# A change to a kernel

A Trainium2 kernel in Tile for eight cores. Each change is traced through the code before it is run; then its result is given, and at the end why.

## The inputs

From the reference program:

~~~python
D_MODEL = 1024
BATCH = 1
SEQ = 1024
DEPTH = 1
N_HEADS = 8
HEAD_DK = 128
HEAD_DV = 128
KEY_DIM = N_HEADS * HEAD_DK
VAL_DIM = N_HEADS * HEAD_DV
QKV_CONV = 4
CHUNK = 64
SC_DIM = D_MODEL
SC_CONV = 3
N_GROUPS = 4
EXPERTS_PER_GROUP = 8
N_EXPERTS = N_GROUPS * EXPERTS_PER_GROUP
TOP_K = 2
D_EXPERT = 512
MOE_BLOCK = 128
N_MOD = 6
EPS = 1e-6
IN_WIDTHS = (2 * KEY_DIM + VAL_DIM, VAL_DIM, N_HEADS, N_HEADS, SC_DIM, SC_DIM, SC_DIM, D_MODEL, D_MODEL)
IN_TOTAL = 2 * KEY_DIM + 2 * VAL_DIM + 2 * N_HEADS + 3 * SC_DIM + 2 * D_MODEL
kernel_name = "hybrid_gdn_shortconv_hmoe_adaln"
_drawn_inputs = setup_float32
def setup_float32(seed: int = 0) -> dict:
    key = jax.random.key(0)
    ks = jax.random.split(key, 32)
    f32 = jnp.float32
    L, D = DEPTH, D_MODEL
    def nrm(k, shape, fan_in, gain=1.0):
        return gain * (fan_in ** -0.5) * jax.random.normal(k, shape, f32)
    def gain_init(k, shape):
        return 1.0 + 0.02 * jax.random.normal(k, shape, f32)
    dt = jnp.exp(jax.random.uniform(ks[8], (L, N_HEADS), f32, float(np.log(1e-3)), float(np.log(1e-1))))
    return {
        "x": jax.random.normal(ks[0], (BATCH, SEQ, D), f32),
        "c": jax.random.normal(ks[1], (BATCH, D), f32),
        "w_ada": nrm(ks[2], (L, D, N_MOD * D), D, 0.5),
        "b_ada": 0.02 * jax.random.normal(ks[3], (L, N_MOD * D), f32),
        "norm1_g": gain_init(ks[4], (L, D)),
        "w_in": nrm(ks[5], (L, D, IN_TOTAL), D),
        "conv_qkv_w": nrm(ks[6], (L, QKV_CONV, 2 * KEY_DIM + VAL_DIM), QKV_CONV),
        "a_log": jnp.log(jax.random.uniform(ks[7], (L, N_HEADS), f32, 1.0, 16.0)),
        "dt_bias": dt + jnp.log(-jnp.expm1(-dt)),
        "onorm_g": gain_init(ks[9], (L, HEAD_DV)),
        "w_proj_a": nrm(ks[10], (L, VAL_DIM, D), VAL_DIM),
        "conv_sc_w": nrm(ks[11], (L, SC_CONV, SC_DIM), SC_CONV),
        "w_proj_b": nrm(ks[12], (L, SC_DIM, D), SC_DIM),
        "w_out": nrm(ks[13], (L, D, D), D),
        "norm2_g": gain_init(ks[14], (L, D)),
        "w_group": nrm(ks[15], (L, D, N_GROUPS), D),
        "b_group": 0.01 * jax.random.normal(ks[16], (L, N_GROUPS), f32),
        "w_expert": nrm(ks[17], (L, D, N_EXPERTS), D),
        "b_expert": 0.01 * jax.random.normal(ks[18], (L, N_EXPERTS), f32),
        "w1": nrm(ks[19], (L, N_EXPERTS, D, D_EXPERT), D),
        "w3": nrm(ks[20], (L, N_EXPERTS, D, D_EXPERT), D),
        "w2": nrm(ks[21], (L, N_EXPERTS, D_EXPERT, D), D_EXPERT),
        "normf_g": gain_init(ks[22], (D,)),
    }
def setup_float32(seed=0):
    import zlib
    import numpy as np
    out = dict(_drawn_inputs(seed))
    spreads = {}
    factors = {'norm1_g': 5.88,
     'onorm_g': 64.0,
     'norm2_g': 27.997,
     'b_group': 64.0,
     'b_expert': 64.0,
     'normf_g': 7.878}
    for name, (base, spread) in spreads.items():
        noise = np.random.default_rng([zlib.crc32(name.encode()), seed]).standard_normal(out[name].shape)
        drawn = base * np.exp(spread * noise) if base else spread * noise
        out[name] = __import__('jax').numpy.asarray(drawn.astype(out[name].dtype))
    for name, factor in factors.items():
        out[name] = (out[name] * factor).astype(out[name].dtype)
    return out
def setup_inputs():
    return {k: jnp.asarray(v).astype(jnp.bfloat16) for k, v in setup_float32(0).items()}
~~~

## The kernel

This version passes the check below. Parts that the changes do not touch are left out, as marked.

~~~python
import concourse.bass as bass
from concourse import mybir
from concourse.libnrt import PhysicalAddress, get_dma_mask_from_physical, logical_to_physical_core_id
F32 = mybir.dt.float32
BF = mybir.dt.bfloat16
I32 = mybir.dt.int32
F16 = mybir.dt.float16
I16 = mybir.dt.int16
U32 = mybir.dt.uint32
ACT = mybir.ActivationFunctionType
ALU = mybir.AluOpType
AX = mybir.AxisListType
GROUPS = [list(range(8))]
EPS = 1e-6
DBG = None
def input_shard_spec():
    ax = ("core_a", "core_b", "hbm")
    return {
        "w1": (None, ax, None, None),
        "w3": (None, ax, None, None),
        "w2": (None, ax, None, None),
    }
def kernel(tc, ins, outs):
    nc = tc.nc
    V, S, G, T, Y = nc.vector, nc.scalar, nc.gpsimd, nc.tensor, nc.sync
    out = outs[0]
    pid = nc.partition_id()
    def dbg(name, ap):
        if DBG is not None:
            d = nc.dram_tensor("dbg_" + name, list(ap.shape), ap.dtype)
            DBG[name] = "dbg_" + name
            Y.dma_start(out=d[:], in_=ap)
    from contextlib import ExitStack
    def after(inst, trig):
        tc.add_manual_dep(
            inst.ins,
            trig.ins.name,
            mybir.DependencyInfo(mybir.DependencyClass.Sync, mybir.DependencyReason.DATA),
            reason="let the exchange take the DMA queue first",
        )
    def order(b, a):
        tc.add_manual_dep(
            b.ins,
            a.ins.name,
            mybir.DependencyInfo(mybir.DependencyClass.NoSync, mybir.DependencyReason.DATA),
            reason="keep one activation table set per run of instructions",
        )
    def exchange(dst, src, rearrange=None, repeat=None, stream=None, behind=None):
        kw = {"rearrange": rearrange} if rearrange else {"repeat": repeat}
        with tc.collective(replica_groups=GROUPS, shared_outs=[dst], sems=1, stream=stream) as cc:
            (recv,) = cc.sems
            inc = cc.remote_dma_broadcast_einops(dst, src, remote_sem=recv, **kw)
            trig = cc.last_trigger
            if behind is not None:
                order(trig, behind)
            cc.wait_inc(recv, inc, acquire=[dst])
        return trig
    with ExitStack() as ctx:
        con = ctx.enter_context(tc.sbuf_pool(name="con", bufs=1))
        per = ctx.enter_context(tc.sbuf_pool(name="per", bufs=1))
        ps = ctx.enter_context(tc.psum_pool(name="ps", bufs=1))
        NB = {"g": 5, "f": 3}
        def bank(t="g"):
            return ps.tile([128, 512], F32, tag=t, name="bk" + t, bufs=NB[t])
        def bankh(t="g"):
            return ps.tile([128, 1024], BF, tag=t, name="bh" + t, bufs=NB[t])
# ... lines 67 to 70 left out
        HN = [slice(0, 512), slice(512, 1024)]
# ... lines 72 to 74 left out
        fa = filA.__enter__()
# ... lines 76 to 78 left out
        st = startc.__enter__()
        st0c = tc.sbuf_pool(name="st0", bufs=1)
        st0 = st0c.__enter__()
        R = con.tile([88, 128], BF, name="R")
        Rc = con.tile([8, 128], BF, name="Rc")
# ... lines 84 to 87 left out
        S.dma_start(out=Rc[:], in_=rows(ins["c"][:, :]))
        wada = st0.tile([128, 8, 2, 128], BF, name="wada")
        for s in range(2):
            Y.dma_start(out=wada[:, :, s, :], in_=wadav[:, :, bass.ds(pid * 128 + s * 1024, 128)])
        xr = st0.tile([128, 8, 1024], BF, name="xr")
# ... lines 93 to 95 left out
        S.dma_start(out=R[0:8, :], in_=rows(ins["c"][:, :]))
        S.dma_start(out=R[8:16, :], in_=rows(ins["norm1_g"][:, :]))
        S.dma_start(out=R[24:72, :], in_=rows(ins["b_ada"][:, :]))
        S.dma_start(out=R[16:24, :], in_=rows(ins["norm2_g"][:, :]))
        S.dma_start(out=R[87:88, :], in_=ins["onorm_g"][:, :])
        identB = con.tile([128, 128], BF, name="identB")
# ... lines 102 to 106 left out
        identF = con.tile([128, 128], F32, name="identF")
        G.memset(identF[:], 1.0)
        G.affine_select(out=identF[:], in_=identF[:], compare_op=ALU.is_equal, fill=0.0, base=0, pattern=[[1, 128]], channel_multiplier=-1)
        zero = con.tile([128, 512], BF, name="zero")
        V.memset(zero[:], 0.0)
        onesF = con.tile([128, 128], F32, name="onesF")
        V.memset(onesF[:], 1.0)
        eps = con.tile([128, 2], F32, name="eps")
# ... lines 115 to 118 left out
        cact = con.tile([128, 8], F32, name="cact")
        i_cact = S.activation(cact[:], cTp[:, 0:8], ACT.Silu)
        chl = con.tile([128, 8, 2], BF, name="chl")
# ... lines 122 to 124 left out
        def busy(n, t, behind):
            b_ = bank(t)
            for i in range(n):
                i_ = T.matmul(b_[:], lhsT=zero[:, 0:128], rhs=zero[:, 0:512], start=True, stop=True)
                behind(i_)
            return i_
        def modpart(wt, n, nm, t, stream=None):
            mp = bank(t)
            for s in range(n):
                for k in range(8):
                    i_ = T.matmul(mp[:, s * 2 : s * 2 + 2], lhsT=wt[:, k, s, :], rhs=chl[:, k, :], start=(k == 0), stop=(k == 7))
            last["mod"] = i_
            mine = con.tile([128, n], F32, name="mine" + nm)
            last["mine"] = V.tensor_reduce(mine[:], mp[:, 0 : 2 * n].rearrange("p (s t) -> p s t", t=2), axis=AX.X, op=ALU.add)
            every = con.tile([128, 8, n], F32, name="every" + nm)
            return every, exchange(every[:], mine[:], repeat="R p f -> S p R f", stream=stream)
        Wraw = {1: st.tile([128, 8, 128], BF, name="Wraw1")}
        ldw = lambda s: Y.dma_start(out=Wraw[s][:], in_=winv[:, :, bass.ds(pid * 128 + offs[s], 128)])
        ev1, trig1 = modpart(wada, 2, "a", "g")
        after(ldw(1), last["mine"])
        Wraw[0] = st.tile([128, 8, 128], BF, name="Wraw0")
        for s in range(2, 7):
            Wraw[s] = fa.tile([128, 8, 128], BF, name="Wraw%d" % s)
        for j in range(4, 8, 2):
            after(Y.dma_start(out=xr[:, j : j + 2, :], in_=ins["x"][0][j * 128 : (j + 2) * 128, :].rearrange("(a p) f -> p a f", p=128)), trig1)
        wba16 = st.tile([128, 8, 16], BF, name="wba16")
        after(Y.dma_start(out=wba16[:], in_=winv[:, :, 4096:4112]), trig1)
        after(ldw(0), trig1)
        hd8 = con.tile([128, 2, 8], BF, name="hd8")
        after(Y.dma_start(out=hd8[:, 0, :], in_=ins["a_log"][0].partition_broadcast(128)), trig1)
        after(Y.dma_start(out=hd8[:, 1, :], in_=ins["dt_bias"][0].partition_broadcast(128)), trig1)
        for s in (2, 3, 6, 5, 4):
            after(ldw(s), trig1)
        wad2 = st.tile([128, 8, 4, 128], BF, name="wad2")
        for s in range(4):
            after(Y.dma_start(out=wad2[:, :, s, :], in_=wadav[:, :, bass.ds(pid * 128 + (s + 2) * 1024, 128)]), trig1)
        wge = con.tile([128, 8, 40], BF, name="wge")
        G.memset(wge[:, :, 4:8], 0.0)
        after(Y.dma_start(out=wge[:, :, 0:4], in_=ins["w_group"][0].rearrange("(k p) c -> p k c", p=128)), trig1)
        after(Y.dma_start(out=wge[:, :, 8:40], in_=ins["w_expert"][0].rearrange("(k p) c -> p k c", p=128)), trig1)
        bge = con.tile([128, 40], BF, name="bge")
        G.memset(bge[:, 4:8], -3.0e38)
        after(Y.dma_start(out=bge[:, 0:4], in_=ins["b_group"][0].partition_broadcast(128)), trig1)
        after(Y.dma_start(out=bge[:, 8:40], in_=ins["b_expert"][0].partition_broadcast(128)), trig1)
        gfc = con.tile([128, 512], BF, name="gfc")
        for c in range(2):
            after(Y.dma_start(out=gfc[c * 64 : c * 64 + 64, :], in_=ins["normf_g"][c * 512 : c * 512 + 512].partition_broadcast(64)), trig1)
        Hd = nc.dram_tensor("Hd", [1024, 1024], BF)
        Md = nc.dram_tensor("Md", [2, 1024], F32)
        Zd = [nc.dram_tensor("Zd%d" % n, [1152, 512], BF) for n in range(2)]
        for n in range(2):
            after(Y.dma_start(out=Zd[n][:, :].rearrange("(p r) f -> p r f", p=128), in_=zero[:].unsqueeze(1).to_broadcast([128, 9, 512])), trig1)
        Wgs = {}
        for gsel in (1, 0):
            for qt in range(4):
                Wg = fb.tile([128, 8, 256], BF, name="Wg", tag="Wg", bufs=8)
# ... lines 181 to 183 left out
        xT = fa.tile([128, 8, 1024], BF, name="xT")
        def make_xT(n, jp, behind=None):
            for kp in range(4):
# ... lines 187 to 191 left out
                c0 = n * 512 + jp * 256
                i_ = (V.tensor_copy if kp % 2 else S.copy)(xT[:, 2 * kp : 2 * kp + 2, c0 : c0 + 256], tp[:, 0:512].rearrange("p (a f) -> p a f", a=2))
                if kp % 2 == 0:
                    last["xev"] = i_
# ... lines 196 to 200 left out
        RT = con.tile([128, 88], F32, name="RT")
        V.tensor_copy(RT[:], cp[:, 0:88])
        make_xT(0, 0)
        sh1 = con.tile([128, 8], F32, name="sh1")
        a1 = con.tile([128, 8], F32, name="a1")
# ... lines 206 to 208 left out
        sh1h = con.tile([128, 8, 2], BF, name="sh1h")
# ... lines 210 to 212 left out
        for s in (1, 0):
            W16[s] = st.tile([128, 8, 128], F16, name="W16%d" % s)
# ... lines 215 to 217 left out
        wbaF = con.tile([128, 8, 2], BF, name="wbaF")
        V.tensor_copy(wbaF[:, :, 0], wba16[:, :, bass.ds(pid, 1)].rearrange("p a b -> p (a b)"))
        V.tensor_copy(wbaF[:, :, 1], wba16[:, :, bass.ds(pid + 8, 1)].rearrange("p a b -> p (a b)"))
        wbas = con.tile([128, 8, 2], F32, name="wbas")
        V.tensor_tensor(wbas[:], wbaF[:], a1[:].unsqueeze(2).to_broadcast([128, 8, 2]), op=ALU.mult)
        wbah = con.tile([128, 8, 4], BF, name="wbah")
        V.tensor_copy(wbah[:, :, 0:2], wbas[:])
        V.tensor_tensor(wbah[:, :, 2:4], wbas[:], wbah[:, :, 0:2], op=ALU.subtract)
        def hilo(s, eng=None):
            Wh = fa.tile([128, 8, 128], BF, name="Wh", tag="Wh", bufs=2)
            Wl = fa.tile([128, 8, 128], BF, name="Wl", tag="Wl", bufs=2)
            if eng is V:
                for k in range(8):
                    V.tensor_scalar(Wh[:, k, :], Wraw[s][:, k, :], a1[:, k : k + 1], None, op0=ALU.mult)
                    V.scalar_tensor_tensor(Wl[:, k, :], Wraw[s][:, k, :], a1[:, k : k + 1], Wh[:, k, :], op0=ALU.mult, op1=ALU.subtract)
                return Wh, Wl
            if eng is not None:
                Wt = (fa if s == 6 else st).tile([128, 8, 128], F32, name="Wt", tag="hf", bufs=1)
                i_ = eng.tensor_tensor(Wt[:], Wraw[s][:], bc8(a1[:]), op=ALU.mult)
                if "gB" in last:
                    order(i_, last["gB"])
            for k in range(8):
                i_ = S.activation(Wh[:, k, :], Wraw[s][:, k, :], ACT.Copy, scale=a1[:, k : k + 1])
                order(i_, le[5])
                if eng is None:
                    V.scalar_tensor_tensor(Wl[:, k, :], Wraw[s][:, k, :], a1[:, k : k + 1], Wh[:, k, :], op0=ALU.mult, op1=ALU.subtract)
            if eng is not None:
                eng.tensor_tensor(Wl[:], Wt[:], Wh[:], op=ALU.subtract)
            return Wh, Wl
        rb = fa.tile([128, 1024], F32, name="rb")
        ssx = con.tile([128, 8], F32, name="ssx")
# ... lines 249 to 251 left out
        def LE(*a, **k):
            i_ = S.activation(*a, **k)
            order(i_, pre)
            le.append(i_)
        def pe(insts):
            for i_ in insts:
                order(i_, last["pe"])
            last["pe"] = insts[-1]
        def proj16(s, n, t):
            b = bank(t)
            pe([T.matmul(b[:], lhsT=W16[s][:, k, :], rhs=xT[:, k, HN[n]], start=(k == 0), stop=(k == 7)) for k in range(8)])
            return b
        bp = bank()
        def ba_cols(js):
            pe([T.matmul(bp[:, j * 4 : j * 4 + 4], lhsT=xT[:, k, j * 128 : (j + 1) * 128], rhs=wbah[:, k, :], start=(k == 0), stop=(k == 7)) for j in js for k in range(8)])
        def c7_cols(s):
            pe([T.matmul(bp[:, 40 + s * 2 : 42 + s * 2], lhsT=Wraw[s][:, k, :], rhs=sh1h[:, k, :], start=(k == 0), stop=(k == 7)) for k in range(8)])
        def squares(js, behind):
            for j in js:
                xq = st0.tile([128, 1024], BF, name="xq", tag="xq", bufs=1)
                i_ = S.activation(xq[:], xr[:, j, :], ACT.Square, accum_out=ssx[:, j : j + 1])
                order(i_, i_cact)
                if behind is not None:
                    order(i_, behind)
        def row_rms(n):
            dg = st0.tile([128, 4, 128], F32, name="dg", tag="dg", bufs=2)
            G.tensor_tensor(dg[:], bcm(identF[:], 4), bcn(ssx[:, n * 4 : n * 4 + 4], 4), op=ALU.mult)
            pb_ = bank()
            pe([T.matmul(pb_[:], lhsT=onesF[:], rhs=fl2(dg[:]), start=True, stop=True)])
            LE(rb[:, HN[n]], pb_[:], ACT.Ln, bias=eps[:, 0:1], scale=1.0 / 1024)
            LE(rb[:, HN[n]], rb[:, HN[n]], ACT.Exp, scale=-0.5)
# ... lines 283 to 293 left out
        shB = st0.tile([128, 16, 128], BF, name="shB")
# ... lines 295 to 305 left out
        def rsq(dst, src, scale, b=None):
            a_ = S.activation(dst, src, ACT.Ln, bias=eps[:, 0:1] if b is None else b, scale=scale)
            return a_, S.activation(dst, dst, ACT.Exp, scale=-0.5)
        rx = con.tile([128, 8], F32, name="rx")
# ... lines 310 to 312 left out
        c7 = con.tile([128, 7], F32, name="c7")
        def const7(ss, t):
            cw = bank(t)
            for s in ss:
                for k in range(8):
                    T.matmul(cw[:, s * 2 : s * 2 + 2], lhsT=Wraw[s][:, k, :], rhs=sh1h[:, k, :], start=(k == 0), stop=(k == 7))
            for s in ss:
                V.tensor_reduce(c7[:, s : s + 1], cw[:, s * 2 : s * 2 + 2], axis=AX.X, op=ALU.add)
        def proj2(WW, n, t):
            b = bank(t)
            for k in range(8):
                for i in range(2):
                    T.matmul(b[:], lhsT=WW[i][:, k, :], rhs=xT[:, k, HN[n]], start=(k == 0 and i == 0), stop=(k == 7 and i == 1))
            return b
        qkv = {}
        def conv_begin(s, pool):
            yt = pool.tile([128, 1028], F32, name="yt", tag="yt", bufs=2)
            acc = pool.tile([128, 1024], F32, name="acc", tag="acc", bufs=2)
            negc = con.tile([128, 2], F32, name="negc%d" % s)
            V.tensor_scalar(yt[:, 0:3], onesF[:, 0:3], c7[:, s : s + 1], -1.0, op0=ALU.mult, op1=ALU.mult)
            w4 = RT[:, 72 + 4 * s : 76 + 4 * s]
            V.tensor_reduce(negc[:, 0:1], w4, axis=AX.X, op=ALU.add)
            V.tensor_tensor(negc[:, 1:2], negc[:, 0:1], c7[:, s : s + 1], op=ALU.mult)
            qkv[s] = gper.tile([128, 1024], F32, name="qkv%d" % s)
            return yt, acc, negc, w4
        def conv_in(n, bk, cs):
            V.tensor_tensor(cs[0][:, 3 + n * 512 : 3 + (n + 1) * 512], bk[:], rb[:, HN[n]], op=ALU.mult)
        def conv_half(s, n, cs):
            yt, acc, negc, w4 = cs
            S.activation(acc[:, HN[n]], yt[:, 3 + n * 512 : 515 + n * 512], ACT.Copy, scale=w4[:, 3:4])
            for t in (2, 1, 0):
                c_ = V.scalar_tensor_tensor(acc[:, HN[n]], yt[:, t + n * 512 : t + n * 512 + 512], w4[:, t : t + 1], acc[:, HN[n]], op0=ALU.mult, op1=ALU.add)
            i_ = S.activation(qkv[s][:, HN[n]], acc[:, HN[n]], ACT.Silu, bias=negc[:, 1:2])
            last["qconv"] = c_
            for l_ in le:
                order(i_, l_)
        V.tensor_reduce(c7[:, 0:2], bp[:, 40:44].rearrange("p (s t) -> p s t", t=2), axis=AX.X, op=ALU.add)
        ba = con.tile([128, 8, 4], F32, name="ba")
        V.tensor_copy(ba[:].rearrange("p a b -> p (a b)"), bp[:, 0:32])
        cba = con.tile([128, 2], F32, name="cba")
        V.tensor_copy(cba[:], bp[:, 36:38])
        st0c.__exit__(None, None, None)
        st1c = tc.sbuf_pool(name="st1", bufs=1)
        st1 = st1c.__enter__()
        cs1 = conv_begin(1, st1)
        cs0 = conv_begin(0, st1)
        bl = con.tile([128, 2, 8], F32, name="bl")
# ... lines 360 to 362 left out
        hdF = con.tile([128, 2], F32, name="hdF")
        V.tensor_copy(hdF[:, 0:1], hd8[:, 0, bass.ds(pid, 1)])
        V.tensor_copy(hdF[:, 1:2], hd8[:, 1, bass.ds(pid, 1)])
        nb0 = con.tile([128, 1], F32, name="nb0")
        V.tensor_tensor(nb0[:], cba[:, 1:2], hdF[:, 1:2], op=ALU.add)
        be = con.tile([128, 4, 8], F32, name="be")
# ... lines 369 to 373 left out
        eb = con.tile([128, 3, 8], F32, name="eb")
# ... lines 375 to 377 left out
        eal = con.tile([128, 1], F32, name="eal")
        LE(eal[:], hdF[:, 0:1], ACT.Exp)
        beta = con.tile([128, 8], F32, name="beta")
# ... lines 381 to 383 left out
        gc = con.tile([128, 8], F32, name="gc")
# ... lines 385 to 388 left out
        TRI = con.tile([128, 2, 128], F32, name="TRI")
# ... lines 390 to 392 left out
        trilS = con.tile([128, 128], F32, name="trilS")
        G.memset(trilS[:], 1.0)
        G.affine_select(out=trilS[:], in_=trilS[:], compare_op=ALU.is_ge, fill=0.0, base=-1, pattern=[[-1, 128]], channel_multiplier=1)
        gB = st1.tile([128, 8, 128], F32, name="gB")
# ... lines 397 to 400 left out
        Gc = con.tile([128, 2, 8], F32, name="Gc")
        V.tensor_copy(Gc[:].rearrange("p a b -> p (a b)"), cl[:, 0:16])
        ngc = con.tile([128, 8], F32, name="ngc")
        V.tensor_scalar(ngc[:], Gc[:, 0, :], -1.0, None, op0=ALU.mult)
        E = st1.tile([128, 8, 128], F32, name="E")
        EL = gper.tile([128, 8, 128], F32, name="EL")
        EU = gper.tile([128, 8, 128], F32, name="EU")
        eGr = st1.tile([128, 1024], F32, name="eGr")
# ... lines 409 to 419 left out
        eG = con.tile([128, 3, 8], F32, name="eG")
# ... lines 421 to 435 left out
        qe = gper.tile([128, 8, 128], F32, name="qe")
        ksq = st1.tile([128, 1024], F32, name="ksq", tag="yt2", bufs=1)
        f_ = con.tile([128, 4, 8], F32, name="f_")
# ... lines 439 to 449 left out
        mk = con.tile([128, 5, 256], I16, name="mk")
        ioi = con.tile([128, 2, 128], I32, name="ioi")
        G.iota(ioi[:, 0, :], pattern=[[1, 128]], base=0, channel_multiplier=0)
        G.iota(ioi[:, 1, :], pattern=[[0, 128]], base=0, channel_multiplier=1)
        xorv = con.tile([128, 128], I32, name="xorv")
        order(V.tensor_tensor(xorv[:], ioi[:, 0, :], ioi[:, 1, :], op=ALU.bitwise_xor), last["qconv"])
        for l in range(5):
            sh = con.tile([128, 128], I32, name="sh", tag="sh", bufs=2)
            V.tensor_scalar(sh[:], xorv[:], l, None, op0=ALU.logical_shift_right)
            V.scalar_tensor_tensor(mk[:, l, 0:128], sh[:], 1.0, trilS[:], op0=ALU.is_equal, op1=ALU.mult)
            V.scalar_tensor_tensor(mk[:, l, 128:256], sh[:], 1.0, TRI[:, 0, :], op0=ALU.is_equal, op1=ALU.mult)
        ev2, trig2 = modpart(wad2, 4, "b", "f", "side")
        m2 = con.tile([128, 8, 4], F32, name="m2")
        for s in range(4):
# ... lines 464 to 466 left out
        gt1h = con.tile([128, 8], F32, name="gt1h")
        V.tensor_scalar(gt1h[:], m2[:, :, 0], 0.5, None, op0=ALU.mult)
        a2 = con.tile([128, 8], F32, name="a2")
        V.scalar_tensor_tensor(a2[:], m2[:, :, 2], 1.0, RT[:, 16:24], op0=ALU.add, op1=ALU.mult)
        st1c.__exit__(None, None, None)
        startc.__exit__(None, None, None)
        gd = tc.sbuf_pool(name="gd", bufs=1)
        gp = gd.__enter__()
        kb = gp.tile([128, 8, 128], F32, name="kb")
        kd = gp.tile([128, 8, 128], F32, name="kd")
        AA = gp.tile([128, 8, 2, 128], BF, name="AA")
        AL = gp.tile([128, 8, 128], BF, name="AL")
        XX = gp.tile([128, 8, 2, 128], BF, name="XX")
        inT = EU
        for j in range(8):
# ... lines 482 to 486 left out
            AF = gp.tile([128, 128], F32, name="AF", tag="AF", bufs=3)
# ... lines 488 to 502 left out
        for l in range(1, 7):
            Pts = []
            for g in range(2):
# ... lines 506 to 509 left out
                Pt = gp.tile([128, 4, 128], BF, name="Pt", tag="Pt", bufs=3)
                S.copy(fl2(Pt[:]), pp[:])
                Pts.append(Pt)
            for g in range(2):
                Pt = Pts[g]
                for hh in range(2):
# ... lines 516 to 523 left out
                    if l < 5:
                        V.copy_predicated(fl(XX[:, j0 : j0 + 2]), mkb(l, 2), fl(u4))
                    else:
                        w = 1 << l
                        for a0 in range(0, 128, 2 * w):
# ... lines 529 to 531 left out
        rk = con.tile([128, 8], F32, name="rk")
        hlf = con.tile([128, 8], F32, name="hlf")
# ... lines 534 to 540 left out
        vb = gp.tile([128, 8, 128], F32, name="vb")
# ... lines 542 to 548 left out
        WW = WWp[3]
        zs = gper.tile([128, 1024], F32, name="zs")
        for n in range(2):
            b = proj2(WW, n, "f")
            zt = fa.tile([128, 512], F32, name="zt", tag="yt", bufs=2)
            V.tensor_tensor(zt[:], b[:], rb[:, HN[n]], op=ALU.mult)
            S.activation(zs[:, HN[n]], zt[:], ACT.Silu, bias=c7[:, 3:4])
        qsq = per.tile([128, 1024], BF, name="qsq", tag="oe", bufs=1)
        for n in range(2):
            S.activation(qsq[:, HN[n]], q_[:, HN[n]], ACT.Square, scale=128.0 * EPS**0.5)
        onesB = con.tile([128, 128], BF, name="onesB")
        G.memset(onesB[:], 1.0)
        W6 = hilo(6, G)
        xTm = per.tile([128, 8, 128], BF, name="xTm")
        V.tensor_copy(xTm[:], xT[:, :, bass.ds(pid * 128, 128)])
        rbm = per.tile([128, 128], F32, name="rbm")
        V.tensor_copy(rbm[:], rb[:, bass.ds(pid * 128, 128)])
        hl = fb.tile([128, 2, 8, 128], BF, name="hl")
        hf = fa.tile([128, 8, 128], F32, name="hf", tag="hf", bufs=1)
        order(G.tensor_tensor(hf[:], xTm[:], bcm(rbm[:], 8), op=ALU.mult), last["AL"])
        G.tensor_tensor(hf[:], hf[:], bc8(a1[:]), op=ALU.mult)
        G.tensor_tensor(hf[:], hf[:], bc8(sh1[:]), op=ALU.add)
        G.tensor_copy(hl[:, 0], hf[:])
        G.tensor_tensor(hl[:, 1], hf[:], hl[:, 0], op=ALU.subtract)
        TT = gp.tile([128, 8, 128], F32, name="TT")
        u_ = gp.tile([128, 8, 128], F32, name="u_")
        wT = gp.tile([128, 8, 128], F32, name="wT")
        for g in range(2):
# ... lines 577 to 582 left out
            E_ = gp.tile([128, 4, 128], F32, name="E_", tag="E_", bufs=2)
            last["E_"] = G.tensor_tensor(E_[:], bcm(identF[:], 4), XX[:, gs, 1, :], op=ALU.subtract)
            Rb = gp.tile([128, 4, 128], BF, name="Rb", tag="Rb", bufs=2)
# ... lines 586 to 600 left out
        om = gp.tile([128, 8, 2, 128], BF, name="om")
        St = None
        for j in range(8):
            vn = gp.tile([128, 128], F32, name="vn", tag="vn", bufs=2)
            if j:
                pa = bank()
                T.matmul(pa[:, 0:128], lhsT=wT[:, j, :], rhs=St[:], start=True, stop=True)
                V.scalar_tensor_tensor(vn[:], pa[:, 0:128], -1.0, u_[:, j, :], op0=ALU.mult, op1=ALU.add)
            else:
                V.tensor_copy(vn[:], u_[:, 0, :])
            Sn = gp.tile([128, 128], F32, name="St", tag="St", bufs=2)
            if j < 7:
                pS = bank()
                T.matmul(pS[:, 0:128], lhsT=kd[:, j, :], rhs=vn[:], start=True, stop=True)
                if j:
                    V.scalar_tensor_tensor(Sn[:], St[:], eG[:, 1, j : j + 1], pS[:, 0:128], op0=ALU.mult, op1=ALU.add)
                else:
                    V.tensor_copy(Sn[:], pS[:, 0:128])
            po = bank()
# ... lines 620 to 627 left out
        for j0, j1 in ((0, 4), (4, 7), (7, 8)):
            nn = slice(j0 * 128, j1 * 128)
            w = (j1 - j0) * 128
            sq = gp.tile([128, 512], F32, name="sq", tag="E_", bufs=2)
            G.tensor_tensor(sq[:, 0:w], oT[:, nn], oT[:, nn], op=ALU.mult)
            so = bank()
            T.matmul(so[:, 0:w], lhsT=onesB[:], rhs=qsq[:, nn], start=True, stop=False)
            T.matmul(so[:, 0:w], lhsT=onesF[:], rhs=sq[:, 0:w], start=False, stop=True)
            ro = gp.tile([128, 512], F32, name="ro", tag="ro", bufs=1)
# ... lines 637 to 641 left out
            o4 = oT[:, nn].rearrange("p (r t) -> p r t", t=128)
            S.copy(om[:, j0:j1, 0, :], o4)
            V.tensor_tensor(om[:, j0:j1, 1, :], o4, om[:, j0:j1, 0, :], op=ALU.subtract)
        dbg("O", oT)
        oe = per.tile([128, 8, 2, 128], BF, name="oe", tag="oe", bufs=1)
        trigo = exchange(oe[:].rearrange("p r a t -> p r (a t)"), om[:].rearrange("p r a t -> p r (a t)"), rearrange="R p S f -> S p R f")
        sxt = fa.tile([128, 1024], F32, name="sxt", tag="acc", bufs=2)
        WW = W6
# ... lines 650 to 653 left out
        sct = fa.tile([128, 1028], F32, name="sct", tag="yt", bufs=2)
        cv = fa.tile([128, 1024], F32, name="cv", tag="acc", bufs=2)
        G.memset(sct[:, 0:2], 0.0)
        WW = hilo(5)
# ... lines 658 to 665 left out
        sbt = fa.tile([128, 1028], F32, name="sbt", tag="yt", bufs=2)
        pbm = per.tile([128, 8, 2, 128], BF, name="pbm")
        WW = hilo(4)
        for n in range(2):
# ... lines 670 to 673 left out
            s8 = y_.rearrange("p (r t) -> p r t", t=128)
            S.copy(pbm[:, n * 4 : n * 4 + 4, 0, :], s8)
            G.tensor_tensor(pbm[:, n * 4 : n * 4 + 4, 1, :], s8, pbm[:, n * 4 : n * 4 + 4, 0, :], op=ALU.subtract)
        pbe = per.tile([128, 8, 2, 128], BF, name="pbe")
        exchange(pbe[:].rearrange("p r a t -> p r (a t)"), pbm[:].rearrange("p r a t -> p r (a t)"), rearrange="R p S f -> S p R f", stream="side")
        filA.__exit__(None, None, None)
        filC = tc.sbuf_pool(name="filC", bufs=1, side="right")
        w3p = filC.__enter__()
        tg = {g: w3p.tile([128, 8, 128], F32, name="tg", tag="tg", bufs=2) for g in (1, 0)}
        W3 = {(i, q): w3p.tile([128, 4096], BF, name="W3", tag="W3", bufs=4) for i in (1, 0) for q in range(2)}
        def ldw3(i, nm):
            for q in range(2):
                G.dma_start(out=W3[(i, q)][:].rearrange("p (k c) -> p k c", c=1024), in_=ins[nm][0].rearrange("(k p) c -> p k c", p=128)[:, 4 * q : 4 * q + 4, :])
# ... lines 687 to 702 left out
        iof = con.tile([128, 128], F32, name="iof")
        G.tensor_copy(iof[:], ioi[:, 0, :])
        pidx = con.tile([128, 4], BF, name="pidx")
        G.tensor_copy(pidx[:], ioi[:, 1, 0:4])
        dump = con.tile([128, 2], F32, name="dump")
        G.tensor_scalar(dump[:, 0:1], pidx[:, 0:1], 1024.0, -1.0, op0=ALU.add, op1=ALU.mult)
        G.tensor_scalar(dump[:, 1:2], pidx[:, 0:1], 1024.0, None, op0=ALU.add)
        hrw = con.tile([128, 2], F32, name="hrw")
# ... lines 711 to 714 left out
        rw8 = con.tile([128, 8], F32, name="rw8")
        G.tensor_scalar(rw8[:], iof[:, 0:8], 64.0, hrw[:, 0:1], op0=ALU.mult, op1=ALU.add)
        cm6 = con.tile([128, 8, 4, 2, 3], BF, name="cm6")
# ... lines 718 to 721 left out
        pair = con.tile([128, 128], F32, name="pair")
        for c in range(2):
            G.tensor_tensor(pair[:, c * 64 : c * 64 + 64], identF[:, 0:64], identF[:, 64:128], op=ALU.add)
        iob = con.tile([128, 128], BF, name="iob")
        G.tensor_scalar(iob[:], iof[:], 1.0, None, op0=ALU.add)
        triB = con.tile([128, 128], BF, name="triB")
        G.tensor_copy(triB[:], TRI[:, 0, :])
        yb = tg[1]
        def wproj(wi, src, half, t):
            b_ = bank(t)
            for m in range(4):
                col = (half * 4 + m) * 128
                for i in range(16):
                    T.matmul(b_[:, m * 128 : (m + 1) * 128], lhsT=W3[(wi, i // 8)][:, (i // 2 % 4) * 1024 + col : (i // 2 % 4) * 1024 + col + 128], rhs=src(i), start=(i == 0), stop=(i == 15))
            return b_
        for half in range(2):
            b_ = wproj(1, lambda i: pbe[:, i // 2, i % 2, :], half, "f")
            V.scalar_tensor_tensor(fl2(yb[:, half * 4 : half * 4 + 4, :]), fl2(tg[1][:, half * 4 : half * 4 + 4, :]), 1.0, b_[:], op0=ALU.add, op1=ALU.mult)
        wov = ins["w_out"][0].rearrange("(k p) c -> p k c", p=128)
        Wo0 = w3p.tile([128, 4096], BF, name="Wo0", tag="Wo0", bufs=1)
        Y.dma_start(out=Wo0[:].rearrange("p (k c) -> p k c", c=1024), in_=wov[:, 0:4])
        sh2b = w3p.tile([128, 1024], F32, name="sh2b")
        Y.dma_start(out=sh2b[:], in_=Md[0].partition_broadcast(128))
        sh2h = con.tile([128, 2, 8], BF, name="sh2h")
        G.tensor_copy(sh2h[:, 0, :], m2[:, :, 1])
        G.tensor_tensor(sh2h[:, 1, :], m2[:, :, 1], sh2h[:, 0, :], op=ALU.subtract)
        shw = w3p.tile([128, 2, 8, 128], BF, name="shw")
# ... lines 749 to 753 left out
        wga = con.tile([128, 8, 40], F32, name="wga")
        G.tensor_tensor(wga[:], wge[:], a2[:].unsqueeze(2).to_broadcast([128, 8, 40]), op=ALU.mult)
        Lc = con.tile([128, 40], F32, name="Lc")
        V.tensor_tensor(Lc[:], lcb[:, 0:40], bge[:], op=ALU.add)
        gd.__exit__(None, None, None)
        gperc.__exit__(None, None, None)
        mid = ctx.enter_context(tc.sbuf_pool(name="mid", bufs=1))
        gt2b = mid.tile([128, 1024], F32, name="gt2b")
        Y.dma_start(out=gt2b[:], in_=Md[1].partition_broadcast(128))
        Wo = [Wo0, mid.tile([128, 4096], BF, name="Wo1", tag="Wo1", bufs=1)]
        after(Y.dma_start(out=Wo[1][:].rearrange("p (k c) -> p k c", c=1024), in_=wov[:, 4:8]), trigo)
        wep = ctx.enter_context(tc.sbuf_pool(name="wep", bufs=1))
        w1v = ins["w1"][0].rearrange("e (k p) h -> p e k h", p=128)
        w3v = ins["w3"][0].rearrange("e (k p) h -> p e k h", p=128)
        w2v = ins["w2"][0].rearrange("e (m p) d -> p e m d", p=128)
        def load_w(e, i, t, trig=None):
            d = Y.dma_start(out=t[:].rearrange("p (k h) -> p k h", h=1024 if i == 2 else 512), in_=(w1v, w3v, w2v)[i][:, e])
            if trig is not None:
                after(d, trig)
        wes = [[wep.tile([128, 4096], BF, name="we%d%d" % (e, i)) for i in range(3)] for e in range(2)]
        for e in range(2):
            for i in range(3):
                load_w(e, i, wes[e][i], trigo)
        mT = fb.tile([128, 8, 128], F32, name="mT", tag="Wg", bufs=8)
        mh = fb.tile([128, 2, 8, 128], BF, name="mh", tag="Wg", bufs=8)
        for half in range(2):
            hs = slice(half * 4, half * 4 + 4)
            b_ = wproj(0, lambda i: oe[:, i // 2, i % 2, :], half, "g")
            V.scalar_tensor_tensor(fl2(mT[:, hs, :]), fl2(tg[0][:, hs, :]), 1.0, b_[:], op0=ALU.add, op1=ALU.mult)
            V.tensor_tensor(mT[:, hs, :], mT[:, hs, :], yb[:, hs, :], op=ALU.add)
            S.copy(mh[:, 0, hs, :], mT[:, hs, :])
            V.tensor_tensor(mh[:, 1, hs, :], mT[:, hs, :], mh[:, 0, hs, :], op=ALU.subtract)
        nw3 = lambda: w3p.tile([128, 4096], BF, name="W3", tag="W3", bufs=4)
        wes.append([nw3(), nw3(), nw3()])
        load_w(2, 0, wes[2][0])
        load_w(2, 1, wes[2][1])
        wes.append([nw3()])
        x1T = fb.tile([128, 8, 128], F32, name="x1T", tag="Wg", bufs=8)
        sq1 = fb.tile([128, 8, 128], F32, name="sq1", tag="Wg", bufs=8)
        th = fb.tile([128, 8, 128], BF, name="th", tag="Wg", bufs=8)
        hrt = fb.tile([128, 512], F32, name="hrt", tag="Wg", bufs=8)
# ... lines 795 to 802 left out
        sqs = [fb.tile([128, 128], F32, name="sqs", tag="Wg", bufs=8) for _ in range(2)]
# ... lines 804 to 821 left out
        r2 = per.tile([128, 1], F32, name="r2")
# ... lines 823 to 827 left out
        L = per.tile([128, 40], F32, name="L")
        V.scalar_tensor_tensor(L[:], lg[:, 0:40], r2[:], Lc[:], op0=ALU.mult, op1=ALU.add)
        hrow = mid.tile([128, 1024], BF, name="hrow")
# ... lines 831 to 835 left out
        x1 = mid.tile([128, 2, 1024], BF, name="x1")
# ... lines 837 to 843 left out
        wes[3] += [w3p.tile([128, 4096], BF, name="Wo0", tag="Wo0", bufs=1), mid.tile([128, 4096], BF, name="Wo1", tag="Wo1", bufs=1)]
# ... lines 845 to 848 left out
        gm8 = late.tile([128, 8], F32, name="gm8")
        gi8 = late.tile([128, 8], U32, name="gi8")
        V.max(gm8[:], g8)
        V.max_index(gi8[:], gm8[:], g8)
        gif = late.tile([128, 1], F32, name="gif")
        V.tensor_copy(gif[:], gi8[:, 0:1])
        gms = late.tile([128, 4], F32, name="gms")
        V.tensor_scalar(gms[:], iof[:, 0:4], gif[:], None, op0=ALU.is_equal)
        ge = late.tile([128, 4], F32, name="ge")
        ngm = late.tile([128, 1], F32, name="ngm")
        V.tensor_scalar(ngm[:], gm8[:, 0:1], -1.0, None, op0=ALU.mult)
        gsum = late.tile([128, 1], F32, name="gsum")
        S.activation(ge[:], L[:, 0:4], ACT.Exp, bias=ngm[:], accum_out=gsum[:])
        el = late.tile([128, 4, 8], F32, name="el")
        V.tensor_tensor(el[:], L[:, 8:40].rearrange("p (a b) -> p a b", a=4), gms[:].unsqueeze(2).to_broadcast([128, 4, 8]), op=ALU.mult)
        e8 = late.tile([128, 8], F32, name="e8")
        V.tensor_reduce(e8[:], el[:].rearrange("p a b -> p b a"), axis=AX.X, op=ALU.add)
        em8 = late.tile([128, 8], F32, name="em8")
        ei8 = late.tile([128, 8], U32, name="ei8")
        V.max(em8[:], e8[:])
        V.max_index(ei8[:], em8[:], e8[:])
        eif = late.tile([128, 2], F32, name="eif")
        V.tensor_copy(eif[:], ei8[:, 0:2])
        dl = late.tile([128, 4], F32, name="dl")
# ... lines 873 to 879 left out
        oh = late.tile([128, 2, 8], F32, name="oh")
# ... lines 881 to 883 left out
        comb = late.tile([128, 32], F32, name="comb")
        cmb = oh[:, 0, :].unsqueeze(1).to_broadcast([128, 4, 8]), gms[:].unsqueeze(2).to_broadcast([128, 4, 8])
        cs = late.tile([128, 64], BF, name="cs")
# ... lines 887 to 892 left out
        cg = late.tile([128, 8, 64], BF, name="cg")
        hd2 = [Hd[h * 512 : h * 512 + 512, :] for h in range(2)]
        with tc.collective(replica_groups=GROUPS, shared_outs=[hd2[0], cg[:], hd2[1]], sems=3) as cc:
            n0 = cc.remote_dma_broadcast_einops(hd2[0], hrow[0:64, :], remote_sem=cc.sems[0], repeat="R p f -> S (R p) f")
            nc_ = cc.remote_dma_broadcast_einops(cg[:], cs[:], remote_sem=cc.sems[1], repeat="R p f -> S p R f")
            n1 = cc.remote_dma_broadcast_einops(hd2[1], hrow[64:128, :], remote_sem=cc.sems[2], repeat="R p f -> S (R p) f")
            cc.wait_inc(cc.sems[1], nc_, acquire=[cg[:]])
            cc.wait_inc(cc.sems[0], n0, acquire=[hd2[0]])
            cc.wait_inc(cc.sems[2], n1, acquire=[hd2[1]])
        msk = late.tile([128, 8, 4], BF, name="msk")
        V.tensor_scalar(msk[:], cg[:, :, bass.ds(pid * 4, 4)], 0.0, None, op0=ALU.is_gt)
# ... lines 904 to 910 left out
        posb = late.tile([128, 4, 8], BF, name="posb")
        V.scalar_tensor_tensor(posb[:].rearrange("p e r -> p r e"), p8, 1.0, msk[:], op0=ALU.add, op1=ALU.mult)
        pos = late.tile([128, 4, 8], F32, name="pos")
        def slots(e0, e1, tg_, pb):
            ne = e1 - e0
            ohts = [w3p.tile([128, 2, 8, 128], BF, name="oht", tag="tg", bufs=2) for _ in range((ne + 1) // 2)]
            wsp = bank()
            wsv = ex.tile([128, ne, 3], F32, name="wsv" + tg_, tag="wsv" + tg_, bufs=1)
            fi = ex.tile([128, ne], F32, name="fi" + tg_, tag="fi" + tg_, bufs=1)
            ix = ex.tile([128, 2, ne], U32, name="ix" + tg_, tag="ix" + tg_, bufs=1)
# ... lines 921 to 923 left out
            for e in range(ne):
# ... lines 925 to 934 left out
                xg = fb.tile([128, 1024], BF, name="xg", tag="Wg", bufs=8)
# ... lines 936 to 940 left out
        def wviews(we):
            return (
                we[0][:].rearrange("p (k h) -> p k h", h=512),
                we[1][:].rearrange("p (k h) -> p k h", h=512),
                we[2][:].rearrange("p (m d) -> p m d", d=1024),
            )
        def tok_in(xg):
            xs = fb.tile([128, 8, 128], BF, name="xs", tag="Wg", bufs=8)
            for q, t in ((0, "g"), (1, "f")):
                b_ = bankh(t)
                for k in range(4):
                    order(T.transpose(b_[:, k * 128 : (k + 1) * 128], xg[:, (q * 4 + k) * 128 : (q * 4 + k + 1) * 128], identB[:]), last["mm"])
                (S.copy if q else V.tensor_copy)(xs[:, q * 4 : q * 4 + 4, :].rearrange("p a b -> p (a b)"), b_[:, 0:512])
            return xs
        def up(xs, wx, parts=1):
            bs = [bank() for _ in range(parts)]
            w = 4 // parts
            for m in range(4):
                for k in range(8):
                    T.matmul(bs[m // w][:, (m % w) * 128 : (m % w + 1) * 128], lhsT=wx[:, k, m * 128 : (m + 1) * 128], rhs=xs[:, k, :], start=(k == 0), stop=(k == 7))
            return bs
        def gate(p1):
            s1 = fb.tile([128, 512], F32, name="s1", tag="Wg", bufs=8)
            last["silu"] = S.activation(s1[:], p1[0][:], ACT.Silu)
            return s1
        def hidden(s1, p3):
            hid = ex.tile([128, 4, 128], BF, name="hid", tag="hid", bufs=2)
            w = 512 // len(p3)
            for i, b_ in enumerate(p3):
                V.tensor_tensor(fl2(hid[:])[:, i * w : (i + 1) * w], b_[:, 0:w], s1[:, i * w : (i + 1) * w], op=ALU.mult)
            return hid
        def down(hid, w2e, wcol, icol):
            for n in range(2):
                Ys = ex.tile([128, 512], BF, name="Ys", tag="Ys", bufs=4)
                b_ = bank("f")
                for m in range(4):
                    T.matmul(b_[:], lhsT=hid[:, m, :], rhs=w2e[:, m, HN[n]], start=(m == 0), stop=(m == 3))
                V.scalar_tensor_tensor(Ys[:], b_[:], wcol, gt2b[:, HN[n]], op0=ALU.mult, op1=ALU.mult)
                last["sc"] = G.indirect_dma_start(out=Zd[n][:, :], out_offset=bass.IndirectOffsetOnAxis(ap=icol, axis=0), in_=Ys[:], in_offset=None, compute_op=ALU.add)
        ix, wsl, xgs, gts = slots(0, 4, "m", posb)
        mark = late.tile([128, 1], F32, name="mark")
        tail = G.memset(mark[:], 0.0)
        order(tail, gts[-1])
        for e, i in ((2, 2), (3, 0), (3, 1), (3, 2)):
            load_w(e, i, wes[e][i], tail)
        cntf = late.tile([128, 5], F32, name="cntf")
        T.matmul(pp[:, 32:64].rearrange("p (r e) -> p r e", e=4), lhsT=onesB[:], rhs=msk[:], start=True, stop=True)
# ... lines 988 to 991 left out
        cnti = late.tile([128, 5], I32, name="cnti")
# ... lines 993 to 995 left out
        for e in range(4):
            w1e, w3e, w2e = wviews(wes[e])
            xs = nxt
            s1 = gate(up(xs, w1e))
# ... lines 1000 to 1004 left out
        down(*pend)
        nany = nc.values_load(cnti[0:1, 4:5], min_val=0, max_val=8)
        with tc.If(nany > 1):
            for e in range(4):
                nblk = nc.values_load(cnti[0:1, e : e + 1], min_val=0, max_val=8)
                with tc.For_i(1, nblk, 1):
                    V.tensor_scalar(pos[:, e, :], pos[:, e, :], -128.0, None, op0=ALU.add)
                    posx = ex.tile([128, 1, 8], BF, name="posx", tag="posx", bufs=1)
                    V.tensor_copy(posx[:, 0, :], pos[:, e, :])
                    xix, xwsl, xxg, _ = slots(e, e + 1, "x", posx)
                    w1e, w3e, w2e = wviews(wes[e])
                    xs = tok_in(xxg[0])
                    s1 = gate(up(xs, w1e))
                    down(hidden(s1, up(xs, w3e)), w2e, xwsl[:, 0:1], xix[:, 1, 0:1])
        ze = [wes[2][h][:].rearrange("p (r f) -> p r f", f=512) for h in range(2)]
        oall = [wes[3][h][:].rearrange("p (r f) -> p r f", f=512) for h in range(2)]
        pre4 = S.preload_act_table_set("natural_log_exp_and_others")
        order(pre4, last["silu"])
# ... lines 1023 to 1031 left out
        with tc.collective(replica_groups=GROUPS, shared_outs=[ze[0], ze[1]], sems=2) as cc:
            incs = [0, 0]
            for h in range(2):
                for c in range(2):
                    incs[h] += cc.remote_dma_broadcast_einops(ze[h][c * 64 : c * 64 + 64], Zd[c][h * 512 : h * 512 + 512, :], remote_sem=cc.sems[h], rearrange="R (S p) f -> S p R f")
            for h in range(2):
                cc.wait_inc(cc.sems[h], incs[h], acquire=[ze[h]])
        ss2 = late.tile([128, 2], F32, name="ss2")
        r3 = late.tile([128, 2], F32, name="r3")
        ob = late.tile([128, 2, 512], BF, name="ob")
        outv = out[0].rearrange("(r h p) (c f) -> h c p r f", r=8, h=2, c=2)
        def phys(arm, r):
            return logical_to_physical_core_id(arm.logical - arm.logical % 8 + r, arm.node_id_4)
        for h in range(2):
            hh = slice(h, h + 1)
            for r in range(8):
                i_ = T.matmul(bx[h][:], lhsT=identB[:], rhs=ze[h][:, r, :], start=False, stop=(r == 7))
                if h:
                    order(i_, last["pair"])
            jk2 = late.tile([128, 512], BF, name="jk2", tag="jk2", bufs=1)
# ... lines 1052 to 1057 left out
        for h in range(2):
            with tc.collective(replica_groups=GROUPS, shared_outs=[oall[h]], sems=1, stream="side" if h else None) as cc:
                (recv,) = cc.sems
                for arm in tc.SwitchCoreId([mybir.EngineType.Pool]):
                    rank = arm.logical % 8
                    dst = PhysicalAddress.from_phys(phys(arm, 0), node_id=arm.node_id_4)
                    cc.remote_dma(
                        oall[h][:, rank, :],
                        ob[:, h, :],
                        remote_sem=recv,
                        pid=dst.pnc,
                        routing_id=dst.rid,
                        dma_engine_mask=get_dma_mask_from_physical(arm.pa.phys, dst.phys),
                    )
                    if rank == 0:
                        n_ = sum(bin(get_dma_mask_from_physical(phys(arm, r), dst.phys)).count("1") for r in range(8))
                        cc.wait_inc(recv, n_, acquire=[oall[h]])
            for c in range(2):
                Y.dma_start(out=outv[h, c], in_=oall[h][c * 64 : c * 64 + 64])
        filC.__exit__(None, None, None)
        filB.__exit__(None, None, None)
~~~

## The check

Each version is built for the chip and then run in the instruction-level simulator with its race detector on. The run must end, and the outputs must be finite and agree with the reference within bounds. A version can fail by a data race, a semaphore race, a deadlock, NaN or inf, wrong values, a read of memory that it has not written, or a refusal by the build. The simulator fills memory that was never written with NaN and refuses most reads of bytes that still belong to an earlier tile. Tile gives a tile its slot at its first write; tiles of one tag take their slots in the order in which the code first writes them, while other ready work may be reordered; a deadlock over slots is found when the kernel is built.

## Change 1, to the kernel above

~~~diff
--- before.py
+++ after.py
@@ -232,7 +232,7 @@
                     V.scalar_tensor_tensor(Wl[:, k, :], Wraw[s][:, k, :], a1[:, k : k + 1], Wh[:, k, :], op0=ALU.mult, op1=ALU.subtract)
                 return Wh, Wl
             if eng is not None:
-                Wt = (fa if s == 6 else st).tile([128, 8, 128], F32, name="Wt", tag="hf", bufs=1)
+                Wt = fa.tile([128, 8, 128], F32, name="Wt", tag="hf", bufs=1)
                 i_ = eng.tensor_tensor(Wt[:], Wraw[s][:], bc8(a1[:]), op=ALU.mult)
                 if "gB" in last:
                     order(i_, last["gB"])
@@ -553,7 +553,7 @@
             zt = fa.tile([128, 512], F32, name="zt", tag="yt", bufs=2)
             V.tensor_tensor(zt[:], b[:], rb[:, HN[n]], op=ALU.mult)
             S.activation(zs[:, HN[n]], zt[:], ACT.Silu, bias=c7[:, 3:4])
-        qsq = per.tile([128, 1024], BF, name="qsq", tag="oe", bufs=1)
+        qsq = gp.tile([128, 1024], BF, name="qsq")
         for n in range(2):
             S.activation(qsq[:, HN[n]], q_[:, HN[n]], ACT.Square, scale=128.0 * EPS**0.5)
         onesB = con.tile([128, 128], BF, name="onesB")
@@ -598,7 +598,8 @@
             S.copy(fl2(u_[:, gs, :]), uu[:])
         oT = EL[:].rearrange("p a b -> p (a b)")
         pre5 = S.preload_act_table_set("natural_log_exp_and_others")
-        om = gp.tile([128, 8, 2, 128], BF, name="om")
+        oo = per.tile([128, 2, 8, 2, 128], BF, name="oo", tag="oo", bufs=1)
+        om, oe = oo[:, 0], oo[:, 1]
         St = None
         for j in range(8):
             vn = gp.tile([128, 128], F32, name="vn", tag="vn", bufs=2)
@@ -643,8 +644,7 @@
             S.copy(om[:, j0:j1, 0, :], o4)
             V.tensor_tensor(om[:, j0:j1, 1, :], o4, om[:, j0:j1, 0, :], op=ALU.subtract)
         dbg("O", oT)
-        oe = per.tile([128, 8, 2, 128], BF, name="oe", tag="oe", bufs=1)
-        trigo = exchange(oe[:].rearrange("p r a t -> p r (a t)"), om[:].rearrange("p r a t -> p r (a t)"), rearrange="R p S f -> S p R f")
+        trigo = exchange(oe.rearrange("p r a t -> p r (a t)"), om.rearrange("p r a t -> p r (a t)"), rearrange="R p S f -> S p R f")
         sxt = fa.tile([128, 1024], F32, name="sxt", tag="acc", bufs=2)
         WW = W6
         for n in range(2):
@@ -664,7 +664,8 @@
             for t in (1, 0):
                 V.scalar_tensor_tensor(cv[:, HN[n]], sct[:, t + n * 512 : t + n * 512 + 512], RT[:, 84 + t : 85 + t], cv[:, HN[n]], op0=ALU.mult, op1=ALU.add)
         sbt = fa.tile([128, 1028], F32, name="sbt", tag="yt", bufs=2)
-        pbm = per.tile([128, 8, 2, 128], BF, name="pbm")
+        pp_ = per.tile([128, 2, 8, 2, 128], BF, name="pp_", tag="pp_", bufs=1)
+        pbm, pbe = pp_[:, 0], pp_[:, 1]
         WW = hilo(4)
         for n in range(2):
             b = proj2(WW, n, "f")
@@ -674,8 +675,7 @@
             s8 = y_.rearrange("p (r t) -> p r t", t=128)
             S.copy(pbm[:, n * 4 : n * 4 + 4, 0, :], s8)
             G.tensor_tensor(pbm[:, n * 4 : n * 4 + 4, 1, :], s8, pbm[:, n * 4 : n * 4 + 4, 0, :], op=ALU.subtract)
-        pbe = per.tile([128, 8, 2, 128], BF, name="pbe")
-        exchange(pbe[:].rearrange("p r a t -> p r (a t)"), pbm[:].rearrange("p r a t -> p r (a t)"), rearrange="R p S f -> S p R f", stream="side")
+        exchange(pbe.rearrange("p r a t -> p r (a t)"), pbm.rearrange("p r a t -> p r (a t)"), rearrange="R p S f -> S p R f", stream="side")
         filA.__exit__(None, None, None)
         filC = tc.sbuf_pool(name="filC", bufs=1, side="right")
         w3p = filC.__enter__()
@@ -1002,6 +1002,9 @@
             if e < 3:
                 nxt = tok_in(xgs[e + 1])
             pend = (hidden(s1, up(xs, w3e, 1 + e // 3)), w2e, wsl[:, e : e + 1], ix[:, 1, e : e + 1])
+        ze = [per.tile([128, 8, 512], BF, name="ze", tag=t_, bufs=1) for t_ in ("pp_", "oo")]
+        back = tc.collective(replica_groups=GROUPS, shared_outs=[z_[:] for z_ in ze], sems=2)
+        cc = back.__enter__()
         down(*pend)
         nany = nc.values_load(cnti[0:1, 4:5], min_val=0, max_val=8)
         with tc.If(nany > 1):
@@ -1016,7 +1019,6 @@
                     xs = tok_in(xxg[0])
                     s1 = gate(up(xs, w1e))
                     down(hidden(s1, up(xs, w3e)), w2e, xwsl[:, 0:1], xix[:, 1, 0:1])
-        ze = [wes[2][h][:].rearrange("p (r f) -> p r f", f=512) for h in range(2)]
         oall = [wes[3][h][:].rearrange("p (r f) -> p r f", f=512) for h in range(2)]
         pre4 = S.preload_act_table_set("natural_log_exp_and_others")
         order(pre4, last["silu"])
@@ -1029,13 +1031,13 @@
                     i_ = T.matmul(b_[c * 64 : c * 64 + 64, :], lhsT=identB[:, h * 64 : h * 64 + 64], rhs=x1[:, i, HN[c]], start=False, stop=False)
             bx.append(b_)
         busy(7, "f", lambda j_: order(j_, i_))
-        with tc.collective(replica_groups=GROUPS, shared_outs=[ze[0], ze[1]], sems=2) as cc:
-            incs = [0, 0]
-            for h in range(2):
-                for c in range(2):
-                    incs[h] += cc.remote_dma_broadcast_einops(ze[h][c * 64 : c * 64 + 64], Zd[c][h * 512 : h * 512 + 512, :], remote_sem=cc.sems[h], rearrange="R (S p) f -> S p R f")
-            for h in range(2):
-                cc.wait_inc(cc.sems[h], incs[h], acquire=[ze[h]])
+        incs = [0, 0]
+        for h in range(2):
+            for c in range(2):
+                incs[h] += cc.remote_dma_broadcast_einops(ze[h][c * 64 : c * 64 + 64], Zd[c][h * 512 : h * 512 + 512, :], remote_sem=cc.sems[h], rearrange="R (S p) f -> S p R f")
+        for h in range(2):
+            cc.wait_inc(cc.sems[h], incs[h], acquire=[ze[h][:]])
+        back.__exit__(None, None, None)
         ss2 = late.tile([128, 2], F32, name="ss2")
         r3 = late.tile([128, 2], F32, name="r3")
         ob = late.tile([128, 2, 512], BF, name="ob")
~~~

### Trace

1. Hunks in order.
 (a) `Wt` always comes from `fa`, tag "hf", bufs=1, instead of `st` for s other than 6.
 (b) `qsq` (2048 B per partition) moves from `per` tag "oe" to `gp`.
 (c) `om` leaves `gp`. `oo` [128,2,8,2,128] BF in `per` holds `om, oe`.
 (d) `oe` loses its own tile, and the exchange takes the views.
 (e) `pp_` in `per` holds `pbm, pbe`, and the second exchange takes those views.
 (f) After the expert loop, `ze` becomes two `per` tiles under tags "pp_" and "oo". A collective is entered there, before `down(*pend)` and `tc.If`.
 (g) The views of `wes[2]` go away.
 (h) Sends and waits keep their place without the `with`, and `back.__exit__` follows.

2. Hunk (a). Could the single "hf" slot of `fa` lock up? Each `Wt` is written by `eng.tensor_tensor(Wt[:], ...)` and last read by `eng.tensor_tensor(Wl[:], Wt[:], Wh[:], op=ALU.subtract)`. In `hilo(6, G)` the engine is GpSimd. The next user, `hf`, is written by GpSimd after `W6 = hilo(6, G)`. An earlier `Wt` needs its `Wh` from ScalarE and a free `Wl`. `Wl` has two slots, freed by `proj2` matmuls of earlier weights. Nothing that frees an earlier `Wt` depends on a later "hf" tile. The earlier `hilo(..., G)` calls are left out. They must come before `startc.__exit__`, since they drew from `st`, so they precede s=6. Closed as far as printed.

3. Hunk (b). `qsq` is written after `gp = gd.__enter__()` by two `S.activation(qsq[:, HN[n]], ...)`. It is read by `T.matmul(so[:, 0:w], lhsT=onesB[:], rhs=qsq[:, nn], start=True, stop=False)` for nn 0:512, 512:896 and 896:1024. `gd.__exit__` comes later. Sharing a tag with `oo` would have made the first `om` write wait for the last of those reads, and the move avoids that.

4. Hunks (c) and (d), shapes. `oo[:, 0]` is [128,8,2,128]. `om[:, j0:j1, 0, :]` with (0,4), (4,7), (7,8) covers all eight blocks, and the matching subtract fills part 1. `om.rearrange("p r a t -> p r (a t)")` gives [128,8,256] and `oe` the same. The views skip no bytes: `om` is bytes 0 to 4095 and `oe` 4096 to 8191. `wproj(0, lambda i: oe[:, i // 2, i % 2, :], ...)` uses i=0 → (0,0), i=7 → (3,1), i=15 → (7,1), each a [128,128] operand from SBUF. Legal.

5. Can incoming `oe` writes hit `om`? Byte ranges are disjoint, and the exchange names only `oe` as `shared_outs`. Its first reader comes after `cc.wait_inc(recv, inc, acquire=[dst])`. If dependencies were tracked over the whole tile, the ready signal would wait for the `om` writes, which precede the send anyway. No cycle.

6. Hunk (e). For n=0 and 1, `S.copy` and `G.tensor_tensor` fill `pbm` blocks 0–3 and 4–7 in both parts. `pbe` has the same byte split and is read in `wproj(1, ...)` after its wait. The name `pp_` differs from the PSUM name `pp`. Closed.

7. Hunk (f), slots. `ze` is 8·512·2 = 8192 B, and `oo` and `pp_` are 2·8·2·128·2 = 8192 B. The old `oe` readers are `wproj(0)` matmuls, the old `pbe` readers `wproj(1)` matmuls. Both feed `mT`, hence the routing, long before the new `ze`. `om` and `pbm` are read by outgoing DMA. Could a peer overwrite them in flight? Each peer computes `hrow` and `cs` only after receiving its blocks of both. All cores then wait for all three counts of the hd2/cg collective before experts run. So every send has landed before any `ze` write.

8. Does the early entry create a circular wait? Entry can announce only that `ze` is free, and step 7 shows that needs nothing from `down(*pend)` or the If. The sends still follow the last `down`. `Zd` contents come from `G.indirect_dma_start(..., compute_op=ALU.add)`, and the sends read `Zd[c][h*512 : h*512+512]` through the same DRAM tensors, so that dependency remains visible. No other collective opens between entry and exit, and `cc` is not rebound there.

9. Does a branch with loops inside an open collective break counts? `nany` differs by core, but no send or `wait_inc` on `cc.sems` lies inside the If. A core with one block skips it; with three blocks, `For_i(1, 3, 1)` runs twice. Either way two increments per `incs[h]` accumulate after it. Loop back edges reset semaphores; whether the collective's own are left alone is the builder's affair. No page gives a rule on it, so this stays an open risk.

10. Hunks (g) and (h). `wes[2][0:2]` lose their last use and nothing else reads `ze` there. `ze[h][c * 64 : c * 64 + 64]` is [64,8,512], as before. Two halves c=0,1 fill 128 partitions before `rhs=ze[h][:, r, :]`, r=0, 3, 7. Both waits with `acquire=[ze[h][:]]` precede the matmuls.

11. Space, since pools are nearly full. `per` rises 4096. Printed tiles, rounded to 32 B where small: `con` about 17376; `per` 8192+8192+2048+512+32+160 = 19136; `fb` 36864; `fa` 59424; `gper` 28672.
 Start phase: `st` without "hf" 16640, `st1` 32800, total 210912, the same as before (+4096 −4096).
 Expert phase: `w3p` 57344, `wep` 49152, `mid` 18432, `ex` about 6500, `late` about 5400, with `con`, `per`, `fb`: about 210200.
 Delta phase: `gp` 51712 now (was 53760), total 213184; before, 211136.

12. The Trainium skill's SBUF page puts the usable part at about 208 KiB, 212992 B. The delta total exceeds it by 192 B with rounding. Unrounded, about 360 B of small-tile padding drops out and it is near 212824, under by 168. Which applies cannot be fixed from the code, and unprinted lines may hold tiles. Correction to any firm reading of step 11: the total neither proves nor excludes a refusal.

13. Weighing. Data flow, shapes and slot reuse close. The riskiest new access is peers writing `ze` over `om`/`oe` and `pbm`/`pbe`. It is closed by the three `wait_inc` lines of the hd2/cg collective. What remains is a build refusal: the delta-phase total within 200 B of the limit, or control flow inside an open collective. Neither is established, so a pass is forecast, with refusal the next likely result.

Verdict before the run: it passes the check (chance of passing: 60 in 100).

### Result

The version was refused by the build.

~~~text
ValueError: Not enough space for pool "gd" with 50.5 kb per partition, max_allocated=0 in MemoryType.SB. There was 50.125 kb per partition left
Pool allocated at kernel.py:539
~~~

## Trying a fix

Step 12 left this total undecided. The message decides it: pool "gd" asks 50.5 kb, step 11's 51712 B, and 50.125 kb is left, 384 B too little. A repair must free 384 B; `qsq` (2048 B) fits the "pp_" slot, idle until `pbm`, whereas `om` occupies "oo" during its reads.

~~~diff
--- before.py
+++ after.py
@@ -554,5 +554,5 @@
             V.tensor_tensor(zt[:], b[:], rb[:, HN[n]], op=ALU.mult)
             S.activation(zs[:, HN[n]], zt[:], ACT.Silu, bias=c7[:, 3:4])
-        qsq = gp.tile([128, 1024], BF, name="qsq")
+        qsq = per.tile([128, 1024], BF, name="qsq", tag="pp_", bufs=1)
         for n in range(2):
             S.activation(qsq[:, HN[n]], q_[:, HN[n]], ACT.Square, scale=128.0 * EPS**0.5)
~~~

"gd" falls to 49664 B, 48.5 kb, below the 50.125 kb left, and "pp_" stays 8192 B. The first write of `pbm` now waits for the `so` matmuls that read `qsq`; these come earlier in the code and need nothing of `pp_`, so no cycle over slots forms. Two risks were hidden by the refusal: 4096 B more in `per` during the expert phase, and compute and `tc.If` inside the open collective. A pass is somewhat more likely. Chance of passing: 64 in 100.

The patched version passed the check.

The 384 B comes from the message; the patch frees 2048 B in "gd". The pass shows that this is enough, and that neither the larger `per` nor `tc.If` inside the open collective fails this check; the patched version was not run on a chip. The patch cures the refusal. It gives up one overlap: writes of `pbm` now wait for the last `so` matmul that reads `qsq`. The other hunks passed together, so none is proven alone.

## Why change 1 failed

The deciding rule, from the message, is that a pool must fit in what the open pools leave. Before the change the slack was 1664 B. `per` then grew by 4096 B, from 12288 B for "oe", `pbm` and `pbe` to 16384 B for `oo` and `pp_`, while `gp` shrank by only 2048 B, from 53760 B, as `om` left and `qsq` came in.

On a chip. The build refuses this version, so no program exists and nothing reaches a chip.

The trace in hindsight. Step 12 reached the right pool and then wrote "Which applies cannot be fixed from the code". The choice between rounded and unrounded sizes was open only because the padding rule was not applied: each SBUF tile is padded to 32 bytes per partition. Its closing claim, that "the total neither proves nor excludes a refusal", is false for the same reason.

Step 11 also left the "yt" tiles unrounded: they are 4112 B each, which pads to 4128 B, so `fa`, with two slots, is 59456 B and not 59424 B. The same holds for `st1`, which is 32832 B and not 32800 B but is closed before "gd" opens. With that rule, and step 11's approximate figure for `con`, its tiles recount to 17376 + 19136 + 59456 + 36864 + 28672 + 51712 = 213216 B. That is 224 B above the 208 KiB (212992 B) in the Trainium skill's SBUF page. Tiles in lines left out could only add to it. The remaining 160 B of the message's shortfall is likely unprinted tiles or a slightly smaller limit.

Step 13 then forecast a pass over a rounded total already above the limit.

Step 9's open risk, control flow inside an open collective, stands unchanged in the patched version, which passed, so it caused no failure in this check.

To carry over. When a change enlarges, adds or moves tiles, add up every pool open at the opening of each pool that the change can affect, that pool included, with tiles padded to 32 bytes per partition. A printed total already over the limit means refusal, since unprinted tiles can only raise it.
